# A change to a kernel

A Trainium2 kernel in Tile. Each change is traced through the code before it is run; then its result is given, and at the end why.

## The inputs

From the reference program:

~~~python
D_MODEL = 1024
BATCH = 1
SEQ = 1024
DEPTH = 2
MLA_HEADS = 8
QK_NOPE_DIM = 128
QK_ROPE_DIM = 64
V_HEAD_DIM = 128
Q_LORA_RANK = 384
KV_LORA_RANK = 256
ROPE_THETA = 10000.0
Q_BLOCK = 128
FOURIER_GROUPS = 4
FOURIER_GROUP_DIM = 128
FOURIER_WIDTH = FOURIER_GROUPS * FOURIER_GROUP_DIM
EVEN_IN_WIDTH = Q_LORA_RANK + KV_LORA_RANK + QK_ROPE_DIM + FOURIER_WIDTH
EVEN_MIX_WIDTH = MLA_HEADS * V_HEAD_DIM + FOURIER_WIDTH
SGU_CHUNK = 128
SGU_GROUPS = 8
SGU_WIDTH = 2 * D_MODEL
SGU_GROUP_DIM = SGU_WIDTH // SGU_GROUPS
D_FF = ((8 * D_MODEL + 3 * 256 - 1) // (3 * 256)) * 256
N_EVEN = (DEPTH + 1) // 2
N_ODD = DEPTH // 2
DN_ALPHA = (2 * DEPTH) ** 0.25
DN_BETA = (8 * DEPTH) ** -0.25
LN_EPS = 1e-5
RMS_EPS = 1e-6
kernel_name = "hybrid_mla_fnet_sgu_deepnorm_encoder"
_drawn_inputs = setup_inputs
def setup_inputs(seed: int = 0) -> dict:
    key = jax.random.key(seed)
    ks = jax.random.split(key, 24)
    def nrm(k, shape, scale):
        return jax.random.normal(k, shape, jnp.float32) * scale
    def gain(k, shape):
        return 1.0 + 0.02 * jax.random.normal(k, shape, jnp.float32)
    def small(k, shape):
        return 0.02 * jax.random.normal(k, shape, jnp.float32)
    E, O, L = N_EVEN, N_ODD, DEPTH
    return {
        "x": jax.random.normal(ks[0], (BATCH, SEQ, D_MODEL), jnp.float32),
        "even_w_in": nrm(ks[1], (E, D_MODEL, EVEN_IN_WIDTH), D_MODEL ** -0.5),
        "even_q_norm": gain(ks[2], (E, Q_LORA_RANK)),
        "even_w_uq": nrm(ks[3], (E, Q_LORA_RANK, MLA_HEADS * (QK_NOPE_DIM + QK_ROPE_DIM)), Q_LORA_RANK ** -0.5),
        "even_kv_norm": gain(ks[4], (E, KV_LORA_RANK)),
        "even_w_uk": nrm(ks[5], (E, KV_LORA_RANK, MLA_HEADS * QK_NOPE_DIM), KV_LORA_RANK ** -0.5),
        "even_w_uv": nrm(ks[6], (E, KV_LORA_RANK, MLA_HEADS * V_HEAD_DIM), KV_LORA_RANK ** -0.5 * DN_BETA),
        "even_w_out": nrm(ks[7], (E, EVEN_MIX_WIDTH, D_MODEL), EVEN_MIX_WIDTH ** -0.5 * DN_BETA),
        "odd_w_in": nrm(ks[8], (O, D_MODEL, 2 * SGU_WIDTH), D_MODEL ** -0.5),
        "odd_sgu_norm_g": gain(ks[9], (O, SGU_WIDTH)),
        "odd_sgu_norm_b": small(ks[10], (O, SGU_WIDTH)),
        "odd_w_spatial": nrm(ks[11], (O, SGU_GROUPS, SGU_CHUNK, SGU_CHUNK), SGU_CHUNK ** -0.5),
        "odd_b_spatial": gain(ks[12], (O, SGU_GROUPS, SGU_CHUNK)),
        "odd_w_out": nrm(ks[13], (O, SGU_WIDTH, D_MODEL), SGU_WIDTH ** -0.5 * DN_BETA),
        "mix_ln_g": gain(ks[14], (L, D_MODEL)),
        "mix_ln_b": small(ks[15], (L, D_MODEL)),
        "ffn_w_gate": nrm(ks[16], (L, D_MODEL, D_FF), D_MODEL ** -0.5),
        "ffn_w_up": nrm(ks[17], (L, D_MODEL, D_FF), D_MODEL ** -0.5 * DN_BETA),
        "ffn_w_down": nrm(ks[18], (L, D_FF, D_MODEL), D_FF ** -0.5 * DN_BETA),
        "ffn_ln_g": gain(ks[19], (L, D_MODEL)),
        "ffn_ln_b": small(ks[20], (L, D_MODEL)),
    }
def setup_inputs(seed=0):
    import zlib
    import numpy as np
    out = dict(_drawn_inputs(seed))
    spreads = {}
    factors = {'even_q_norm': 8.0,
     'even_w_uq': 5.425,
     'even_kv_norm': 8.0,
     'even_w_uk': 5.743,
     'even_w_uv': 4.923,
     'odd_sgu_norm_g': 8.0,
     'odd_sgu_norm_b': 8.0,
     'odd_b_spatial': 8.0}
    for name, (base, spread) in spreads.items():
        noise = np.random.default_rng([zlib.crc32(name.encode()), seed]).standard_normal(out[name].shape)
        drawn = base * np.exp(spread * noise) if base else spread * noise
        out[name] = __import__('jax').numpy.asarray(drawn.astype(out[name].dtype))
    for name, factor in factors.items():
        out[name] = (out[name] * factor).astype(out[name].dtype)
    return out
~~~

## The kernel

This version passes the check below. Parts that the changes do not touch are left out, as marked.

~~~python
import math
from contextlib import ExitStack
import numpy as np
import concourse.bass as bass
import concourse.tile as tile
from concourse import mybir
from concourse.masks import make_identity
F32 = mybir.dt.float32
F32R = mybir.dt.float32r
AF = mybir.ActivationFunctionType
ALU = mybir.AluOpType
AX = mybir.AxisListType
P = 128
D = 1024
S = 1024
NT = S // P
HEADS = 8
QL = 384
KVL = 256
NOPE = 128
ROPE = 64
FG = 4
FD = 128
DFF = 2816
SGU = 2048
ALPHA = 4.0 ** 0.25
LN_EPS = 1e-5
RMS_EPS = 1e-6
SCALE = (NOPE + ROPE) ** -0.5
# ... lines 30 to 58 left out
    def cols(w, width=P, kn=8):
        k, n = w.shape
        w = w.reshape(k // (kn * P), kn, P, n // width, width).transpose(3, 0, 2, 1, 4)
        return c(w.reshape(-1, P, kn * width))
# ... lines 63 to 99 left out
class Trunk:
    def __init__(self, tc, aps, out):
        self.tc, self.nc, self.a, self.out = tc, tc.nc, aps, out
        self.uid = 0
    def name(self, s):
        self.uid += 1
        return f"{s}{self.uid}"
    def pool(self, name, side, bufs=1):
        return self.tc.tile_pool(name=self.name(name), bufs=bufs, side=side, reuse_waits="tile")
    def shift(self, pool, n):
        self.nc.gpsimd.memset(pool.tile([P, n // 4], F32, tag=self.name("pad"), name=self.name("pad"), bufs=1), 0.0)
    def sub(self, out, a, b):
        self.nc.vector.tensor_tensor(out, a, b, op=ALU.subtract)
    def split(self, hi, lo, src):
        a = self.nc.scalar.copy(hi, src)
        return a.ins, self.nc.vector.tensor_tensor(lo, src, hi.bitcast(F32), op=ALU.subtract).ins
    def mm3(self, ps, l, r, start, stop, skip=False):
        (lh, ll), (rh, rl) = l, r
        mm = self.nc.tensor.matmul
        mm(ps, lh, rh, start=start, stop=False, skip_group_check=skip)
        mm(ps, lh, rl, start=False, stop=False, skip_group_check=skip)
        mm(ps, ll, rh, start=False, stop=stop, skip_group_check=skip)
    def mm_bank(self, shape=(P, 512)):
        return self.ps.tile(list(shape), F32, tag="mm", name=self.name("mm"), bufs=4)
    def s_bank(self, shape=(P, 2, 512)):
        return self.ps.tile(list(shape), F32, tag="S", name=self.name("S"), bufs=2)
    def raw_tile(self):
        pool, bufs = self.rcycle[self.rcount % len(self.rcycle)]
        self.rcount += 1
        return pool.tile([P, 1024], F32, tag="raw", name=self.name("raw"), bufs=bufs)
    def raw(self, src):
        r = self.raw_tile()[:, :src.shape[1]]
        self.last_x = self.nc.sync.dma_start(r, src).ins
        return r
    def unit(self, src, kn=None):
        r = self.raw(src)
        n = src.shape[1]
        hi, lo = (t[:, :n] for t in self.wpair())
        self.split(hi, lo, r)
        if kn is None:
            return hi, lo
        return tuple(t.rearrange("p (k c) -> p k c", k=kn) for t in (hi, lo))
    def open_weights(self, es, raw, split):
        self.wp = es.enter_context(self.pool("wts", "left"))
        self.wbufs = raw, split
        self.rcycle, self.rcount = [(self.wp, raw)], 0
        self.less_weights()
    def more_weights(self):
        n = self.wbufs[1]
        self.wcycle, self.wcount = [(self.wx, 1)] + [(self.wp, n)] * n, 0
    def less_weights(self):
        self.wcycle, self.wcount = [(self.wp, self.wbufs[1])], 0
    def wpair(self):
        pool, bufs = self.wcycle[self.wcount % len(self.wcycle)]
        self.wcount += 1
        return tuple(pool.tile([P, 1024], F32R, tag=t, name=self.name(t), bufs=bufs) for t in ("whi", "wlo"))
    def xT_tiles(self, pool):
        return [tuple(pool.tile([P, 8, 512], F32R, tag=f"x{h}{b}", name=self.name("xT")) for h in "hl") for b in range(2)]
    def projT(self, ps, u, xT, tb, off=0, kn=8, width=P):
        hi, lo = u
        xh, xl = xT[tb]
        for k in range(kn):
            c = slice(off, off + width)
            self.mm3(ps, (hi[:, k, c], lo[:, k, c]), (xh[:, k, :], xl[:, k, :]), k == 0, k == kn - 1)
    def rstd_of(self, out, var, eps, mul=None):
        nc = self.nc
        n = out.shape[1]
        if mul is None:
            nc.vector.tensor_scalar(out, var, eps, None, op0=ALU.add)
        else:
            nc.vector.tensor_scalar(out, var, mul, eps, op0=ALU.mult, op1=ALU.add)
        nc.gpsimd.tensor_tensor(out, out, self.mhalf[:, :n], op=ALU.pow)
    def norm_of(self, x):
        nc = self.nc
        st = self.small.tile([P, 2, 6], F32, tag="st", name=self.name("st"))
        mv = self.small.tile([P, 2], F32, tag="mv", name=self.name("mv"))
        rs = self.small.tile([P, 1], F32, tag="rs", name=self.name("rs"))
        for c in range(2):
            nc.vector.bn_stats(st[:, c, :], x[:, c * 512:(c + 1) * 512])
        nc.vector.bn_aggr(mv, st)
        self.rstd_of(rs, mv[:, 1:2], LN_EPS)
        return mv, rs
    def run(self):
        tc, nc, a = self.tc, self.nc, self.a
        with ExitStack() as top:
            dr = top.enter_context(tc.tile_pool(name="dram", bufs=1, space=bass.MemoryType.DRAM))
# ... lines 186 to 188 left out
            self.ident = cp.tile([P, P], F32, name="ident")
            make_identity(nc, self.ident)
            self.ones = cp.tile([P, P], F32, name="ones")
            nc.vector.memset(self.ones, 1.0)
            nc.scalar.copy(self.small.tile([P, 1], F32, tag="nm", name="warm"), self.ones[:, 0:1])
            self.mhalf = cp.tile([P, 8], F32, name="mhalf")
            nc.vector.memset(self.mhalf, -0.5)
            D_ = lambda n, s, k: [dr.tile(s, F32, name=f"{n}{i}") for i in range(k)]
# ... lines 197 to 199 left out
            def stage(n, W, H):
                k = len(W) // 2
                self.stage[n] = {"W": W, "H": H, **{x: D_(f"{n}{x}_", [P, D], k) for x in ("SA", "SB", "TA", "TB")}}
# ... lines 203 to 209 left out
            with ExitStack() as fs:
                self.ps = fs.enter_context(tc.tile_pool(name="psum", bufs=2, space=bass.MemoryType.PSUM, reuse_waits="tile"))
                self.even_front(mix)
            with ExitStack() as ms:
                self.pb = ms.enter_context(tc.tile_pool(name="psumb", bufs=1, space=bass.MemoryType.PSUM, reuse_waits="tile"))
# ... lines 215 to 218 left out
                self.xo = tuple(xp.tile([P, 5, 2, 4, 256], F32R, name=f"xo{x}") for x in "hl")
# ... lines 220 to 224 left out
                def pre(l):
                    self.less_weights()
                    w0[l] = [self.right_operands(*gate_up(l)(0))]
                    self.more_weights()
                    rest = self.early_operands(*gate_up(l)(1))
                    w0[l].append((next(rest), rest))
                def pre_v():
                    self.less_weights()
                    w0["v"] = self.v_begin(0)
                    self.more_weights()
                G = self.stage
# ... lines 236 to 244 left out
    LO, HI = slice(0, 512), slice(512, 1024)
    def bank(self, i, shape=(P, 512)):
        return self.pb.tile(list(shape), F32, tag=f"b{i}", name=self.name("b"), bufs=1)
    def m_tile(self, tag, shape=(P, 1024), bufs=None):
        bufs = {"x": 5, "y": 2, "q": 2}.get(tag, bufs)
        return self.mp.tile(list(shape), F32, tag=tag, name=self.name(tag), bufs=bufs)
    def behind(self, *marks):
        es = ExitStack()
        for m in marks:
            if m is not None:
                es.enter_context(self.tc.issue_after(m))
        return es
    def page_sums(self, r0, r1, p0, p1):
        tt, lo, hi = self.nc.vector.tensor_tensor, self.LO, self.HI
        tt(r1[:, hi], p0[:, hi], p1[:, hi], op=ALU.add)
        tt(r0[:, hi], p0[:, lo], p0[:, hi], op=ALU.subtract)
        tt(r0[:, lo], r1[:, hi], p0[:, lo], op=ALU.subtract)
        tt(r1[:, lo], p1[:, lo], r0[:, lo], op=ALU.subtract)
    def weight_sums(self, r0, r1):
        tt, lo, hi = self.nc.vector.tensor_tensor, self.LO, self.HI
        tt(r0[:, lo], r0[:, hi], r0[:, lo], op=ALU.subtract)
        tt(r0[:, hi], r1[:, hi], r0[:, hi], op=ALU.subtract)
        tt(r1[:, hi], r1[:, hi], r0[:, lo], op=ALU.subtract)
        tt(r1[:, lo], r1[:, hi], r1[:, lo], op=ALU.subtract)
    def job(self, st, m, pages, tile=None):
        nc = self.nc
        r0, r1 = (tile or self.raw_tile)(), (tile or self.raw_tile)()
        for r, s in zip((r0, r1), st["H" if pages else "W"][2 * m:2 * m + 2]):
            nc.gpsimd.dma_start(r, s)
        def finish(mark):
            with self.behind(mark):
                self.page_sums(r0, r1, r0, r1) if pages else self.weight_sums(r0, r1)
            for r, d in zip((r0, r1), "SA SB".split() if pages else "TA TB".split()):
                nc.gpsimd.dma_start(st[d][m], r)
        return finish
    def direct(self, st, m, p0, p1, tile):
        r0, r1 = tile(), tile()
        self.page_sums(r0, r1, p0, p1)
        self.nc.gpsimd.dma_start(st["SA"][m], r0)
        self.nc.gpsimd.dma_start(st["SB"][m], r1)
    def left(self, o):
        return [x[:, o] for x in self.xa] if o < 2 else [x[:, o - 2] for x in self.xo]
    def operand(self, o, s):
        return [x[:, s // 2, :, s % 2 * P:(s % 2 + 1) * P] for x in self.left(o)]
    def turned(self, z, banks, tile, gT, bT):
        nc = self.nc
        w = tile.rearrange("p (k c) -> p k c", k=8)
        pss = [self.bank(i, (P, 4, P)) for i in banks]
        for k in range(8):
            nc.tensor.transpose(pss[k // 4][:, k % 4, :], z[:, k * P:(k + 1) * P], self.ident)
        for k in range(8):
            nc.scalar.activation(w[:, k, :], pss[k // 4][:, k % 4, :], AF.Identity, bias=bT[:, k:k + 1], scale=gT[:, k:k + 1])
        return w[:, 0:4, :], w[:, 4:8, :]
    def turned_two(self, zs, tiles, gT, bT):
        nc = self.nc
        ws = [t.rearrange("p (k c) -> p k c", k=4) for t in tiles]
        pss = [self.bank(i, (P, 2, 256)) for i in range(4)]
        for k in range(8):
            for i, z in enumerate(zs):
                nc.tensor.transpose(pss[k // 2][:, k % 2, i * P:(i + 1) * P], z[:, k * P:(k + 1) * P], self.ident)
        for k in range(8):
            nc.scalar.activation(ws[k // 4][:, k % 4, :], pss[k // 2][:, k % 2, :], AF.Identity, bias=bT[:, k:k + 1], scale=gT[:, k:k + 1])
        return ws
    def source(self, st, p, m):
        lo, hi = self.LO, self.HI
        h0, h1, w0, w1 = st["H"][2 * m], st["H"][2 * m + 1], st["W"][2 * m], st["W"][2 * m + 1]
        sa, sb, ta, tb = (st[n][m] for n in ("SA", "SB", "TA", "TB"))
        return {1: (h0[:, lo], w0[:, lo]), 2: (h1[:, lo], w1[:, lo]), 3: (sb[:, lo], w1[:, hi]), 4: (h1[:, hi], tb[:, lo]),
                5: (sb[:, hi], ta[:, lo]), 6: (sa[:, lo], tb[:, hi]), 7: (sa[:, hi], ta[:, hi])}[p]
    def stream(self, st, p, ms, raws, pairs):
        out = []
        for side in range(2):
            r, (h, l) = raws(), pairs()
            n = 512 * len(ms)
            for i, m in enumerate(ms):
                sp = self.nc.sync.dma_start(r[:, i * 512:(i + 1) * 512], self.source(st, p, m)[side]).ins
            self.marks = (sp, *self.split(h[:, :n], l[:, :n], r[:, :n]))
            out.append((h, l))
        return out
    def groups(self, st):
        M = len(st["W"]) // 2
        return [[0]] * (M % 2) + [[m, m + 1] for m in range(M % 2, M, 2)]
    def lead(self, st, n):
        self.ahead = [self.stream(st, 1, g, self.raw_tile, self.wpair) for g in self.groups(st)[:n]]
    def reduce(self, st, resid, rgb, ln, keep, pre=None, left=()):
        nc, a = self.nc, self.a
        lo, hi = self.LO, self.HI
        left = list(left)
        M = len(st["W"]) // 2
# ... lines 334 to 341 left out
        def pairs():
            count[0] += 1
            return cells[(count[0] - 1) % len(cells)]
        raws = lambda: rx.tile([P, D], F32, tag="rx", name=self.name("rx"), bufs=6)
        tmp = lambda: rx.tile([P, D], F32, tag="gb", name=self.name("gb"), bufs=2)
        if keep is not None:
            gT, bT = (self.m_tile(x, (P, 8), 2) for x in ("gT", "bT"))
            nc.gpsimd.dma_start(gT, a["ln_gT"][ln[0], ln[1]])
            nc.gpsimd.dma_start(bT, a["ln_bT"][ln[0], ln[1]])
        token = lambda half, s: s // 2 * 4 + half * 2 + s % 2
        xt = {(1, s): self.m_tile("x") for s in range(4)}
        for s, tag in enumerate("xqqy"):
            xt[0, s] = self.m_tile(tag)
        ops, acc, stats, kept = {(1, g): o for g, o in enumerate(self.ahead)}, {}, {}, {}
        def load(p, g):
            if (p, g) not in ops:
                ops[p, g] = self.stream(st, p, groups[g], raws, pairs)
        def mm(p, g, s):
            if p in (6, 7):
                acc[p, s] = acc[1 if p == 6 else 6, s]
            elif (p, s) not in acc:
                acc[p, s] = self.bank((4 if p in (1, 3) else 0) + s)
            (hh, hl), (uh, ul) = ops[p, g]
            for i, m in enumerate(groups[g]):
                c, r = slice(i * 512 + s * P, i * 512 + (s + 1) * P), slice(i * 512, (i + 1) * 512)
                self.mm3(acc[p, s], (hh[:, c], hl[:, c]), (uh[:, r], ul[:, r]), m == 0 and p not in (6, 7), m == M - 1, p in (6, 7))
        def add(half, s, c, p, first=False, op=ALU.add):
            x = xt[half, s][:, c]
            if first:
                nc.vector.scalar_tensor_tensor(x, x, ALPHA, acc[p, s], ALU.mult, op)
            else:
                nc.vector.tensor_tensor(x, x, acc[p, s], op=op)
        def residual(half):
            for s in range(4):
                nc.gpsimd.dma_start(xt[half, s], resid[token(half, s)])
        def gained(half, s):
            if rgb is not None:
                x = xt[half, s]
                with self.behind(self.marks[2]):
                    nc.vector.tensor_tensor(x, x, rg, op=ALU.mult)
                    nc.vector.tensor_tensor(x, x, rb, op=ALU.add)
        def stat(half, s, c):
            if (half, s) not in stats:
                stats[half, s] = self.small.tile([P, 2, 6], F32, tag="st", name=self.name("st"))
            nc.vector.bn_stats(stats[half, s][:, c, :], xt[half, s][:, c * 512:(c + 1) * 512])
        def norm(half, s):
            x, t = xt[half, s], token(half, s)
            mv = self.small.tile([P, 2], F32, tag="mv", name=self.name("mv"))
            rs = self.small.tile([P, 1], F32, tag="rs", name=self.name("rs"))
            nc.vector.bn_aggr(mv, stats.pop((half, s)))
            self.rstd_of(rs, mv[:, 1:2], LN_EPS)
            if keep is not None:
                nc.vector.tensor_scalar(x, x, mv[:, 0:1], rs, op0=ALU.subtract, op1=ALU.mult)
                nc.gpsimd.dma_start(keep[t], x)
                return
            w = 512 if (half, s) == (0, 3) else D
            for c in range(0, D, w):
                c = slice(c, c + w)
                nc.vector.scalar_tensor_tensor(x[:, c], x[:, c], mv[:, 0:1], fg[:, c], ALU.subtract, ALU.mult)
                nc.vector.scalar_tensor_tensor(x[:, c], x[:, c], rs, fb[:, c], ALU.mult, ALU.add)
                nc.sync.dma_start(self.out[0, t * P:(t + 1) * P, c], x[:, c])
        def turn1(s):
            if keep is None:
                return
            l, h = self.turned(xt[1, s], (0, 1) if s % 2 == 0 else (2, 3), self.m_tile("yxxx"[s]), gT, bT)
            self.split(*self.operand(self.A22, s), h)
            nc.vector.tensor_tensor(h, l, h, op=ALU.add)
            self.split(*self.operand(self.S1, s), h)
            kept[1, s] = l, h
        def turn0(q):
            ws = self.turned_two([xt[0, 2 * q + i] for i in range(2)], [self.m_tile("xq"[q]) for _ in range(2)], gT, bT)
            for o, w in zip((self.A11, self.A12), ws):
                self.late = self.split(*(x[:, q] for x in self.left(o)), w)[1]
            for i in range(2):
                kept[0, 2 * q + i] = tuple(w[:, :, i * P:(i + 1) * P] for w in ws)
        def sums(s):
            (a11, a12), (a21, s1) = kept[0, s], kept[1, s]
            self.sub(s1, s1, a11)
            self.split(*self.operand(self.S2, s), s1)
            self.sub(a12, a12, s1)
            self.split(*self.operand(self.S4, s), a12)
            self.sub(a21, a11, a21)
            self.split(*self.operand(self.S3, s), a21)
        def normed1(s):
            for c in range(2):
                stat(1, s, c)
            norm(1, s)
        def spread(jobs, k, of):
            i0, i1 = len(jobs) * k // of, len(jobs) * (k + 1) // of
            for j in jobs[i0:i1]:
                j()
        slots = range(4)
        for p in (1, 5, 6, 4, 7, 2):
            for g in range(n):
                load(p, g)
                if p == 1 and g == 1:
                    load(1, 2)
                    if rgb is not None:
                        rg, rb = (self.bcast(tmp(), a["ln_" + x][rgb[0], rgb[1]]) for x in "gb")
                    residual(0)
                    last = self.job(st, M - 1, True) if st is self.stage["mix"] else None
                if p == 5 and g == 0:
                    residual(1)
                if p == 6 and g == 0 and keep is None:
                    fg, fb = (self.bcast(self.raw_tile(), a["ln_" + x][ln[0], ln[1]]) for x in "gb")
                if p == 4 and g == 0 and pre is not None:
                    with self.behind(*self.marks):
                        pre()
                if p in (1, 5) and g > 1:
                    spread([lambda s=s: gained(p == 5, s) for s in slots], g - 2, n - 2)
                if p == 2:
                    spread([lambda s=s: normed1(s) for s in slots], g, n)
                for s in slots:
                    mm(p, g, s)
                    if p == 1 and s % 2 == 1 and left:
                        left.pop(0)()
                    if g == n - 1:
                        if p == 1:
                            add(0, s, lo, p, True)
                        elif p == 5:
                            add(0, s, hi, p, True)
                            add(1, s, hi, p, True)
                        elif p == 6:
                            add(0, s, hi, p)
                        elif p == 4:
                            add(1, s, lo, p, True, ALU.subtract)
                        elif p == 7:
                            add(1, s, lo, p)
                            add(1, s, hi, p)
                        else:
                            add(0, s, lo, p)
                            stat(0, s, 0)
                if (p, g) == (5, 0) and last is not None:
                    last(self.marks[2])
        assert not left
        for g in range(n):
            load(3, g)
            if g < n - 2:
                for s in slots:
                    mm(3, g, s)
                spread([lambda s=s: turn1(s) for s in slots], g, n - 2)
        for s in slots:
            for g in (n - 2, n - 1):
                mm(3, g, s)
            add(0, s, hi, 3)
            stat(0, s, 1)
            norm(0, s)
# ... lines 489 to 491 left out
        self.xa = tuple(xa.tile([P, 2, 2, 4, 256], F32R, name=self.name("xa" + x)) for x in "hl")
        def all_sums():
            with self.behind(self.late):
                for s in slots:
                    sums(s)
        return [lambda q=q: turn0(q) for q in range(2)], all_sums
    def bcast(self, t, src):
        self.nc.sync.dma_start(t, src.partition_broadcast(P))
        return t
    def right_operands(self, w1, w2):
        g, u = self.raw(w1), self.raw(w2)
        v = self.raw_tile()
        lo, hi = self.LO, self.HI
        out, pairs = {}, [self.wpair() for _ in range(4)]
        def cells(i, src, *names):
            h, l = pairs[i]
            w = 512 * len(names)
            self.split(h[:, :w], l[:, :w], src)
            for i, n in enumerate(names):
                out[n] = tuple(x[:, i * 512:(i + 1) * 512].rearrange("p (k c) -> p k c", k=4) for x in (h, l))
        self.sub(v[:, hi], u[:, lo], g[:, lo])
        cells(1, g, "b11", "b21")
        self.sub(g[:, lo], u[:, hi], u[:, lo])
        self.sub(u[:, lo], u[:, hi], v[:, hi])
        self.sub(v[:, lo], u[:, lo], g[:, hi])
        cells(0, v, "t4", "t1")
        cells(2, u, "t2", "b22")
        cells(3, g[:, lo], "t3")
        return out
    def early_operands(self, w1, w2):
        g, u = self.raw(w1), self.raw(w2)
        v = self.raw_tile()
        lo, hi = self.LO, self.HI
        out = {}
        def cells(src, *names):
            h, l = self.wpair()
            w = 512 * len(names)
            self.split(h[:, :w], l[:, :w], src)
            for i, n in enumerate(names):
                out[n] = tuple(x[:, i * 512:(i + 1) * 512].rearrange("p (k c) -> p k c", k=4) for x in (h, l))
# ... lines 532 to 542 left out
    def seven(self, w, banks, tiles, emit):
        nc = self.nc
        def prod(ps, r, o, start):
            bh, bl = w[r]
            ps = ps.rearrange("p (b c) -> p b c", b=2)
            for k in range(4):
                self.mm3(ps, (bh[:, k, :], bl[:, k, :]), [x[:, :, k, :] for x in self.left(o)], start and k == 0, k == 3, not start)
        def kept(ps, t, i):
            t = t[:, i * 512:(i + 1) * 512]
            nc.scalar.copy(t, ps)
            return t
        E = self.bank(banks[0])
        prod(E, "t4", self.A22, True)
        k1 = self.m_tile(tiles[0])
        p4 = kept(E, k1, 0)
        yield
        B = self.bank(banks[1])
        prod(B, "t1", self.S1, True)
        p5 = kept(B, k1, 1)
        yield
        A = self.bank(banks[2])
        prod(A, "b11", self.A11, True)
        yield
        C = self.bank(banks[3])
        prod(C, "b21", self.A12, True)
        k2 = self.m_tile(tiles[1])
        p1 = kept(A, k2, 0)
        emit(0, 0, C, p1, ALU.add)
        yield
        prod(A, "t2", self.S2, False)
        u2 = kept(A, k2, 1)
        yield
        prod(B, "b22", self.S4, False)
        emit(0, 1, B, u2, ALU.add)
        yield
        prod(A, "t3", self.S3, False)
        emit(1, 0, A, p4, ALU.subtract)
        emit(1, 1, A, p5, ALU.add)
        yield
    def go(self, g, n=7):
        for _ in range(n):
            next(g)
    def ffn(self, w0, weights, st, pend):
# ... lines 586 to 588 left out
        def unit(j, w, tiles="yy"):
            sg = {}
            def emit(half, col, ps, sb, op):
                if col == 0:
                    self.last_v = nc.vector.tensor_tensor(sb, ps, sb, op=op).ins
                    nc.scalar.activation(sb, sb, AF.Silu)
                    sg[half] = sb
                    return
                if j not in page:
                    page[j] = self.m_tile("x")
                h = page[j][:, half * 512:(half + 1) * 512]
                self.last_v = nc.vector.tensor_tensor(h, ps, sb, op=op).ins
                nc.vector.tensor_tensor(h, h, sg[half], op=ALU.mult)
            return self.seven(w, sets[j % 2], tiles, emit)
        tile = lambda: self.m_tile("x")
        def store(j):
            nc.gpsimd.dma_start(st["H"][j], page[j])
            if j % 2 == 1:
                self.direct(st, j // 2, page.pop(j - 1), page.pop(j), tile)
# ... lines 608 to 621 left out
        for j in range(2, 22):
            u = unit(j, self.right_operands(*weights(j)))
            job = self.job(st, jobs.pop(0), False, lambda: self.m_tile("q")) if j % 2 == 0 or j == 21 else None
            self.go(u, 4)
            if job is not None:
                job(self.last_v)
            if j == 21:
                self.lead(st, 2)
# ... lines 630 to 635 left out
        def cell(n, src):
            h, l = self.wpair()
            self.split(h, l, src)
            w[n] = tuple(x.rearrange("p (k c) -> p k c", k=4) for x in (h, l))
# ... lines 640 to 653 left out
    def v_begin(self, pi):
        cells = self.v_cells(pi)
        return cells, next(cells)
    def spatial(self, vw, st, pend):
        nc, a = self.nc, self.a
        tile = lambda: self.m_tile("x")
        with ExitStack() as es:
            sp = es.enter_context(self.pool("stat", "right"))
            vst = sp.tile([P, NT, 8, 6], F32, name="vst")
            bk = [4, 5, 6, 7, 0, 1, 2, 3]
            for pi in range(4):
                self.v_pair(pi, vw if pi == 0 else self.v_begin(pi), vst, pend if pi == 0 else None, bk, lambda: [self.job(st, pi * 2 + i, False, tile) for i in range(2)])
                bk = [bk[i] for i in (6, 7, 0, 1, 2, 3, 4, 5)]
            self.less_weights()
            mv, rstd, ogT, obT = (self.m_tile(n, s, 1) for n, s in (("vmv", (P, NT, 2)), ("vrs", (P, NT)), ("og", (P, 16)), ("ob", (P, 16))))
            shift = self.small.tile([P, NT], F32, tag="ms", name="vshift")
            for t, n in ((ogT, "o_gT"), (obT, "o_bT")):
                nc.gpsimd.dma_start(t, a[n])
            vx = [self.wx.tile([P, 1024], F32R, tag=t, name=self.name(t), bufs=1).bitcast(F32) for t in ("whi", "wlo")]
            vts = [vx[i // 2][:, i % 2 * 512:(i % 2 + 1) * 512] for i in range(4)]
            wsT, BB = self.m_tile("q", (P, 8, P)), self.m_tile("q", (P, 8, P))
            nc.gpsimd.dma_start(wsT.rearrange("p g q -> p (g q)"), a["o_ws"])
            def stats():
                for t in range(NT):
                    nc.vector.bn_aggr(mv[:, t, :], vst[:, t].rearrange("p g s -> p (g s)"))
                self.rstd_of(rstd, mv[:, :, 1], LN_EPS)
                nc.vector.tensor_tensor(shift, mv[:, :, 0], rstd, op=ALU.mult)
                nc.vector.tensor_scalar(shift, shift, -1.0, None, op0=ALU.mult)
            def biases(i):
                bs = self.raw_tile()[:, :512]
                nc.sync.dma_start(bs, a["o_bs"][i * 512:(i + 1) * 512].partition_broadcast(P))
                ws = self.bank(2 + i, (P, 4, P))
                nc.tensor.matmul(ws, self.ones, wsT[:, i * 4:i * 4 + 4, :], start=True, stop=True)
                bs = bs.rearrange("p (g q) -> p g q", g=4)
                for j in range(8):
                    nc.vector.scalar_tensor_tensor(BB[:, j, :], ws[:, j // 2, :], obT[:, i * 8 + j:i * 8 + j + 1], bs[:, j // 2, :], ALU.mult, ALU.add)
            jobs = [(g, jj, half) for g in range(8) for jj in range(2) for half in range(2)]
            pg = {}
            def load(n):
                if n < len(jobs):
                    g, jj, half = jobs[n]
                    vt = vts[n % 4].rearrange("p (b s c) -> p b s c", b=2, s=2)
                    vd = self.vd[g].rearrange("p (b h s) c -> p b h s c", b=2, h=2)
                    for b in range(2):
                        nc.gpsimd.dma_start(vt[:, b], vd[:, b, half, :, jj * P:(jj + 1) * P])
            def normed(n):
                if n >= len(jobs):
                    return
                g, jj, half = jobs[n]
                vt = vts[n % 4].rearrange("p (b s c) -> p b s c", b=2, s=2)
                with self.tc.issue_after(self.last_a):
                    for s in range(4):
                        t = s // 2 * 4 + half * 2 + s % 2
                        vz = vt[:, s // 2, s % 2, :]
                        nc.scalar.activation(vz, vz, AF.Identity, bias=shift[:, t:t + 1], scale=rstd[:, t:t + 1])
            def mixed(n):
                normed(n + 1)
                g, jj, half = jobs[n]
                j = 2 * g + jj
                ss = self.bank(2 + n % 2, (P, 4, P))
                vt = vts[n % 4].rearrange("p (s c) -> p s c", s=4)
                for s in range(4):
                    nc.tensor.matmul(ss[:, s, :], vt[:, s, :], wsT[:, g, :], start=True, stop=True)
                nc.vector.scalar_tensor_tensor(vt, ss, ogT[:, j:j + 1], BB[:, j % 8, :].unsqueeze(1).broadcast_to([P, 4, P]), ALU.mult, ALU.add)
                u = pg[j][:, half * 512:(half + 1) * 512]
                nc.vector.tensor_tensor(u, u, vts[n % 4], op=ALU.mult)
                load(n + 4)
                c = slice(half * 512, (half + 1) * 512)
                nc.gpsimd.dma_start(st["H"][j][:, c], pg[j][:, c])
            def summed(g, *marks):
                p0, p1 = pg.pop(2 * g), pg.pop(2 * g + 1)
                with self.behind(*marks):
                    self.page_sums(p0, p1, p0, p1)
                nc.gpsimd.dma_start(st["SA"][g], p0)
                nc.gpsimd.dma_start(st["SB"][g], p1)
            for g in range(8):
                w = self.right_operands(a["o_u"][2 * g], a["o_u"][2 * g + 1])
                for i in range(2):
                    pg[2 * g + i] = self.m_tile("x")
                def emit(half, col, ps, sb, op, g=g):
                    u = pg[2 * g + col][:, half * 512:(half + 1) * 512]
                    self.last_v = nc.vector.tensor_tensor(u, ps, sb, op=op).ins
                    self.last_a = nc.scalar.activation(u, u, AF.Gelu).ins
                unit = self.seven(w, [(4, 5, 6, 7, 0, 1)[(g * 4 + i) % 6] for i in range(4)], "yy", emit)
                for i in range(7):
                    self.go(unit, 1)
                    if g == 0 and i == 3:
                        stats()
                        biases(0)
                        for n in range(4):
                            load(n)
                    if g == 0 and i == 6:
                        normed(0)
                    if g > 0 and i in (0, 1, 3, 5):
                        mixed((g - 1) * 4 + (0, 1, 1, 2, 2, 3)[i])
                    if g > 1 and i == 0:
                        summed(g - 2, self.last_v)
                    if g == 4 and i == 6:
                        biases(1)
                    if g == 7 and i == 3:
                        self.lead(st, 1)
                    if g == 7 and i == 6:
                        mixed(28)
            return [lambda: mixed(29), lambda: (summed(6, self.marks[2]), mixed(30)), lambda: mixed(31), lambda: summed(7, self.marks[2])]
    def v_pair(self, pi, cells, vst, pend, bk, jobs):
        nc = self.nc
        s = {}
        cells, w = cells
        def new(n, b):
            s[n, b] = self.bank(bk["EBAC".index(n) * 2 + b])
            return s[n, b]
        def prod(ps, r, o, b, start):
            bh, bl = w[r]
            xh, xl = self.left(o)
            for i in range(2):
                c = slice(i * P, (i + 1) * P)
                for k in range(4):
                    for m, (l, r) in enumerate(((xh, bh), (xh, bl), (xl, bh))):
                        nc.tensor.matmul(ps[:, i * 256:(i + 1) * 256], l[:, b, k, c], r[:, k, :], start=start and k == 0 and i == 0 and m == 0,
                                         stop=k == 3 and i == 1 and m == 2, skip_group_check=True)
        def kept(ps, n, tag, b):
            if b == 0:
                s[n] = self.m_tile(tag)
            s[n, b] = s[n][:, b * 512:(b + 1) * 512]
            nc.scalar.copy(s[n, b], ps)
        def emit(half, col, b, ps, vo, op):
            g, t0 = pi * 2 + col, b * 4 + half * 2
            self.last_v = nc.vector.tensor_tensor(vo, ps, vo, op=op).ins
            nc.scalar.activation(vo, vo, AF.Gelu)
            for i in range(2):
                nc.vector.bn_stats(vst[:, t0 + i, g, :], vo[:, i * 256:(i + 1) * 256])
            nc.gpsimd.dma_start(self.vd[g][:, t0:t0 + 2, :], vo.rearrange("p (t c) -> p t c", t=2))
        for n in (4, 5, 1, 2, 6, 3, 7):
            if n in (6, 3):
# ... lines 788 to 790 left out
            if n == 3:
                for j in jobs:
                    j(self.last_v)
            for b in range(2):
                if pend is not None and b == 0 and n in (4, 5):
                    pend[0][n - 4]()
                if n == 4:
                    prod(new("E", b), "t4", self.A22, b, True)
                    kept(s["E", b], "p4", "y", b)
                elif n == 5:
                    prod(new("B", b), "t1", self.S1, b, True)
                    kept(s["B", b], "p5", "y", b)
                elif n == 1:
                    prod(new("A", b), "b11", self.A11, b, True)
                elif n == 2:
                    prod(new("C", b), "b21", self.A12, b, True)
                    kept(s["A", b], "p1", "q", b)
                    emit(0, 0, b, s["C", b], s["p1", b], ALU.add)
                elif n == 6:
                    prod(s["A", b], "t2", self.S2, b, False)
                    kept(s["A", b], "u2", "q", b)
# ... lines 812 to 820 left out
    def even_front(self, mix):
        nc, a = self.nc, self.a
        col = lambda i: self.unit(a["w_in"][i], 8)
        with ExitStack() as keep:
            cn = keep.enter_context(self.pool("cn", "left"))
            rc = cn.tile([P, S], F32, name="rope_c")
            rs = cn.tile([P, S], F32, name="rope_s")
            pair = lambda n: (cn.tile([P, S], F32R, name=n + "h"), cn.tile([P, S], F32R, name=n + "l"))
# ... lines 829 to 831 left out
            gq = cn.tile([P, 3], F32, name="gq")
            gkv = cn.tile([P, 2], F32, name="gkv")
            with ExitStack() as fs:
                self.shift(fs.enter_context(self.pool("top", "right")), 224)
                fp = fs.enter_context(self.pool("fefo", "left"))
                fe = [fp.tile([P, 512], F32, name=f"fe{i}") for i in range(FG)]
                fo = [fp.tile([P, 512], F32, name=f"fo{i}") for i in range(FG)]
                f512 = fp.tile([P, FG], F32, name="f512")
                chan = fp.tile([P, 2, 66], F32, name="chan")
                with ExitStack() as es:
# ... lines 842 to 844 left out
                    craw = lambda: rp.tile([P, S], F32, tag="craw", name=self.name("craw"), bufs=3)
                    def load_x(tb, kc):
                        r = self.raw(a["xT"][tb, kc]) if tb else craw()
                        if tb == 0:
                            nc.sync.dma_start(r, a["xT"][tb, kc])
                        r = r.rearrange("p (k c) -> p k c", k=2)
                        hi, lo = xT[tb]
                        k = slice(kc * 2, kc * 2 + 2)
                        self.split(hi[:, k, :], lo[:, k, :], r)
# ... lines 854 to 895 left out
                    def fold(g, between=None):
                        u = col(6 + g)
                        up = rp.tile([P, 512], F32, tag="fr", name=self.name("fr"), bufs=2)
# ... lines 899 to 911 left out
                    def q_latent(i):
                        u = col(3 + i)
                        qr.append(craw())
                        for tb in range(2):
                            ps = self.mm_bank()
                            self.projT(ps, u, xT, tb)
                            nc.scalar.copy(qr[i][:, tb * 512:(tb + 1) * 512], ps)
# ... lines 919 to 935 left out
    def rotate_a(self, pool, ps):
        nc = self.nc
        t = pool.tile([P, 512], F32, tag="rt", name=self.name("rt"))
        w = pool.tile([P, 512], F32, tag="rw", name=self.name("rw"))
        nc.scalar.copy(t, ps)
        for b in range(4):
            nc.sync.dma_start(w[b * 32:(b + 1) * 32, :], t[(b ^ 1) * 32:((b ^ 1) + 1) * 32, :])
        return t, w
    def rotate_b(self, tw, c, s):
        nc = self.nc
        t, w = tw
        nc.vector.tensor_tensor(t, t, c, op=ALU.mult)
        nc.gpsimd.tensor_tensor(w, w, s, op=ALU.mult)
        nc.vector.tensor_tensor(t, t, w, op=ALU.add)
        return t
    def rotate(self, pool, ps, c, s):
        return self.rotate_b(self.rotate_a(pool, ps), c, s)
    def rms(self, craw, gain, dst, rp):
        nc, n = self.nc, len(craw)
        ms = self.mm_bank((P, NT, 2))
        for tb in range(2):
            c = slice(tb * 512, (tb + 1) * 512)
            sq = [rp.tile([P, 512], F32, tag="sq", name=self.name("sq"), bufs=2) for _ in range(2)]
# ... lines 959 to 965 left out
        msb = self.small.tile([P, NT], F32, tag="ms", name=self.name("msb"))
        self.rstd_of(msb, ms[:, :, 0], RMS_EPS, mul=1.0 / (n * P))
        dgs = [rp.tile([P, 4, P], F32, tag=t, name=self.name("dg")) for t in ("rt", "rw")]
# ... lines 969 to 979 left out
    def fourier(self, fe, fo, f512, chan, mix):
        nc, a = self.nc, self.a
        H = FD // 2
        with ExitStack() as es:
            self.shift(es.enter_context(self.pool("gap", "right")), 96)
            gp = es.enter_context(self.pool("gf", "right"))
            T = lambda shape, dt, name: gp.tile(shape, dt, name=self.name(name))
# ... lines 987 to 1056 left out
            for i in range(2):
                for j in range(2):
                    y = gp.tile([P, S], F32, tag="yT", name=self.name("yT"), bufs=3)
# ... lines 1060 to 1073 left out
    def attention(self, cq, ckv, kr, rc, rs, mix):
        nc, a = self.nc, self.a
        with ExitStack() as es:
# ... lines 1077 to 1080 left out
            def T(shape, dt, tag, bufs=1):
                n = pads.pop(tag, 0)
                if n:
                    self.shift(ap, n)
                return ap.tile(shape, dt, tag=tag, name=self.name(tag), bufs=bufs)
            def weights(hp):
                st[hp] = {"ur": self.unit(a["w_uqr"][hp], 3), "un": self.unit(a["w_uqn"][hp], 3), "ukv": self.unit(a["w_ukv"][hp], 2)}
            def up(ps, u, n, c, src, tb):
                s = slice(tb * 512, (tb + 1) * 512)
                for k in range(n):
                    self.mm3(ps, (u[0][:, k, c], u[1][:, k, c]), (src[k][0][:, s], src[k][1][:, s]), k == 0, k == n - 1)
            def rope(hp, tb):
                d = st[hp]
                if tb == 0:
                    d["qs"] = [T([P, S], F32R, "qs", 3) for h in range(2)]
                s = slice(tb * 512, (tb + 1) * 512)
                ps = self.mm_bank()
                up(ps, d["ur"], 3, slice(0, P), cq, tb)
                d["rot"] = self.rotate_a(ap, ps)
            def rope2(hp, tb):
                d = st[hp]
                s = slice(tb * 512, (tb + 1) * 512)
                rr = self.rotate_b(d["rot"], rc[:, s], rs[:, s])
                lo = d["rot"][1]
                for h in range(2):
                    p = slice(h * 64, (h + 1) * 64)
                    qs = d["qs"][h]
                    self.split(qs[p, s], lo[p, :], rr[p, :])
                    o = slice((1 - h) * 64, (2 - h) * 64)
                    nc.sync.dma_start(qs.bitcast(F32)[o, s], lo[p, :])
            def qk(hp, h, which, tb):
                d = st[hp]
                if tb == 0:
                    d[which, h] = tuple(T([P, S], F32R, f"{which}{x}{h}") for x in "hl")
                s = slice(tb * 512, (tb + 1) * 512)
                c = slice(h * P, (h + 1) * P)
                ps = self.mm_bank()
                if which == "q":
                    up(ps, d["un"], 3, c, cq, tb)
                else:
                    up(ps, d["ukv"], 2, c, ckv, tb)
                self.split(d[which, h][0][:, s], d[which, h][1][:, s], ps)
# ... lines 1123 to 1136 left out
            def scores(hp, h, qt):
# ... lines 1138 to 1145 left out
                nm = self.small.tile([P, 1], F32, tag="nm", name=self.name("nm"))
                den = self.small.tile([P, 1], F32, tag="den", name=self.name("den"))
# ... lines 1148 to 1167 left out
            def pv(hp, h, qb):
                d = st[hp]
                page, pt = T([P, 256], F32, "page"), d.pop(("ptr", h, qb))
                ps = self.mm_bank((P, 256))
                vh, vl = d["v"][h]
                for kt in range(NT):
                    ph, pl = (t[:, kt % 4, :] for t in pt[kt // 4])
                    self.mm3(ps, (vh[:, kt, :], vl[:, kt, :]), (ph, pl), kt == 0, kt == NT - 1)
                nc.scalar.copy(page, ps)
                o = qb % 2 * 512 + qb // 2 * 256
                nc.sync.dma_start(mix[hp * 2 + h][:, o:o + 256], page)
            def front(hp):
                qks = [lambda tb=tb, w=w: qk(hp, 0, w, tb) for w in "qk" for tb in range(2)]
                return [lambda: rope(hp, 0), qks[0], lambda: rope2(hp, 0), lambda: rope(hp, 1), qks[1], lambda: rope2(hp, 1), qks[2], qks[3]] + [lambda t=t: val(hp, t) for t in range(4)]
            def back(hp):
                return [lambda tb=tb, w=w: qk(hp, 1, w, tb) for w in "qk" for tb in range(2)]
# ... lines 1184 to 1215 left out
def trunk(tc, aps, out):
    Trunk(tc, aps, out).run()
def kernel(**inputs):
    import concourse.bacc as bacc
    from concourse.bass_utils import run_bass_kernel_spmd
    nc = bacc.Bacc("TRN2", target_bir_lowering=False, num_devices=1)
    arrays = {**layouts(inputs), **tables()}
    aps = {n: nc.dram_tensor(n, v.shape, mybir.dt.from_np(v.dtype), kind="ExternalInput").ap() for n, v in arrays.items()}
    out = nc.dram_tensor("out", (1, S, D), F32, kind="ExternalOutput").ap()
    with tile.TileContext(nc) as tc:
        trunk(tc, aps, out)
    r = run_bass_kernel_spmd(nc, [arrays], core_ids=[0])
    return r.results[0]["out"]
~~~

## The check

Each version is built for the chip and then run in the instruction-level simulator with its race detector on. The run must end, and the outputs must be finite and agree with the reference within bounds. A version can fail by a data race, a semaphore race, a deadlock, NaN or inf, wrong values, a read of memory that it has not written, or a refusal by the build. The simulator fills memory that was never written with NaN and refuses most reads of bytes that still belong to an earlier tile. Tile gives a tile its slot at its first write; tiles of one tag take their slots in the order in which the code first writes them, while other ready work may be reordered; a deadlock over slots is found when the kernel is built.

## Change 1, to the kernel above

~~~diff
--- before.py
+++ after.py
@@ -371,9 +371,10 @@
                 nc.vector.scalar_tensor_tensor(x, x, ALPHA, acc[p, s], ALU.mult, op)
             else:
                 nc.vector.tensor_tensor(x, x, acc[p, s], op=op)
-        def residual(half):
-            for s in range(4):
-                nc.gpsimd.dma_start(xt[half, s], resid[token(half, s)])
+        def residual(half, s):
+            with self.behind(self.marks[2]):
+                nc.vector.memset(xt[half, s][:, 0:1], 0.0)
+            nc.gpsimd.dma_start(xt[half, s], resid[token(half, s)])
         def gained(half, s):
             if rgb is not None:
                 x = xt[half, s]
@@ -438,17 +439,27 @@
                     load(1, 2)
                     if rgb is not None:
                         rg, rb = (self.bcast(tmp(), a["ln_" + x][rgb[0], rgb[1]]) for x in "gb")
-                    residual(0)
                     last = self.job(st, M - 1, True) if st is self.stage["mix"] else None
-                if p == 5 and g == 0:
-                    residual(1)
+                if p == 1 and 0 < g < 3:
+                    for s in (2 * g - 2, 2 * g - 1):
+                        residual(0, s)
+                if (p == 1 and g == n - 1) or (p == 5 and g == 0):
+                    for s in (0, 1) if p == 1 else (2, 3):
+                        residual(1, s)
                 if p == 6 and g == 0 and keep is None:
                     fg, fb = (self.bcast(self.raw_tile(), a["ln_" + x][ln[0], ln[1]]) for x in "gb")
                 if p == 4 and g == 0 and pre is not None:
                     with self.behind(*self.marks):
                         pre()
-                if p in (1, 5) and g > 1:
-                    spread([lambda s=s: gained(p == 5, s) for s in slots], g - 2, n - 2)
+                if p == 1 and g > 1:
+                    spread([lambda s=s: gained(0, s) for s in slots], g - 2, n - 1)
+                if p == 5 and g == 0:
+                    spread([lambda s=s: gained(0, s) for s in slots], n - 2, n - 1)
+                if p == 5 and g > 0:
+                    spread([lambda s=s: gained(1, s) for s in slots], g - 1, n - 1)
+                if (p, g) == (5, 1):
+                    for s in slots:
+                        add(0, s, lo, 1, True)
                 if p == 2:
                     spread([lambda s=s: normed1(s) for s in slots], g, n)
                 for s in slots:
@@ -456,9 +467,7 @@
                     if p == 1 and s % 2 == 1 and left:
                         left.pop(0)()
                     if g == n - 1:
-                        if p == 1:
-                            add(0, s, lo, p, True)
-                        elif p == 5:
+                        if p == 5:
                             add(0, s, hi, p, True)
                             add(1, s, hi, p, True)
                         elif p == 6:
@@ -666,7 +675,6 @@
                 bk = [bk[i] for i in (6, 7, 0, 1, 2, 3, 4, 5)]
             self.less_weights()
             mv, rstd, ogT, obT = (self.m_tile(n, s, 1) for n, s in (("vmv", (P, NT, 2)), ("vrs", (P, NT)), ("og", (P, 16)), ("ob", (P, 16))))
-            shift = self.small.tile([P, NT], F32, tag="ms", name="vshift")
             for t, n in ((ogT, "o_gT"), (obT, "o_bT")):
                 nc.gpsimd.dma_start(t, a[n])
             vx = [self.wx.tile([P, 1024], F32R, tag=t, name=self.name(t), bufs=1).bitcast(F32) for t in ("whi", "wlo")]
@@ -677,8 +685,6 @@
                 for t in range(NT):
                     nc.vector.bn_aggr(mv[:, t, :], vst[:, t].rearrange("p g s -> p (g s)"))
                 self.rstd_of(rstd, mv[:, :, 1], LN_EPS)
-                nc.vector.tensor_tensor(shift, mv[:, :, 0], rstd, op=ALU.mult)
-                nc.vector.tensor_scalar(shift, shift, -1.0, None, op0=ALU.mult)
             def biases(i):
                 bs = self.raw_tile()[:, :512]
                 nc.sync.dma_start(bs, a["o_bs"][i * 512:(i + 1) * 512].partition_broadcast(P))
@@ -701,11 +707,11 @@
                     return
                 g, jj, half = jobs[n]
                 vt = vts[n % 4].rearrange("p (b s c) -> p b s c", b=2, s=2)
-                with self.tc.issue_after(self.last_a):
+                with self.tc.issue_after(self.last_v):
                     for s in range(4):
                         t = s // 2 * 4 + half * 2 + s % 2
                         vz = vt[:, s // 2, s % 2, :]
-                        nc.scalar.activation(vz, vz, AF.Identity, bias=shift[:, t:t + 1], scale=rstd[:, t:t + 1])
+                        nc.vector.tensor_scalar(vz, vz, mv[:, t, 0:1], rstd[:, t:t + 1], op0=ALU.subtract, op1=ALU.mult)
             def mixed(n):
                 normed(n + 1)
                 g, jj, half = jobs[n]
@@ -718,14 +724,10 @@
                 u = pg[j][:, half * 512:(half + 1) * 512]
                 nc.vector.tensor_tensor(u, u, vts[n % 4], op=ALU.mult)
                 load(n + 4)
-                c = slice(half * 512, (half + 1) * 512)
-                nc.gpsimd.dma_start(st["H"][j][:, c], pg[j][:, c])
-            def summed(g, *marks):
-                p0, p1 = pg.pop(2 * g), pg.pop(2 * g + 1)
-                with self.behind(*marks):
-                    self.page_sums(p0, p1, p0, p1)
-                nc.gpsimd.dma_start(st["SA"][g], p0)
-                nc.gpsimd.dma_start(st["SB"][g], p1)
+                if half == 1:
+                    nc.gpsimd.dma_start(st["H"][j], pg[j])
+                    if jj == 1:
+                        self.direct(st, g, pg.pop(j - 1), pg.pop(j), self.raw_tile)
             for g in range(8):
                 w = self.right_operands(a["o_u"][2 * g], a["o_u"][2 * g + 1])
                 for i in range(2):
@@ -733,7 +735,7 @@
                 def emit(half, col, ps, sb, op, g=g):
                     u = pg[2 * g + col][:, half * 512:(half + 1) * 512]
                     self.last_v = nc.vector.tensor_tensor(u, ps, sb, op=op).ins
-                    self.last_a = nc.scalar.activation(u, u, AF.Gelu).ins
+                    nc.scalar.activation(u, u, AF.Gelu)
                 unit = self.seven(w, [(4, 5, 6, 7, 0, 1)[(g * 4 + i) % 6] for i in range(4)], "yy", emit)
                 for i in range(7):
                     self.go(unit, 1)
@@ -746,15 +748,11 @@
                         normed(0)
                     if g > 0 and i in (0, 1, 3, 5):
                         mixed((g - 1) * 4 + (0, 1, 1, 2, 2, 3)[i])
-                    if g > 1 and i == 0:
-                        summed(g - 2, self.last_v)
                     if g == 4 and i == 6:
                         biases(1)
                     if g == 7 and i == 3:
                         self.lead(st, 1)
-                    if g == 7 and i == 6:
-                        mixed(28)
-            return [lambda: mixed(29), lambda: (summed(6, self.marks[2]), mixed(30)), lambda: mixed(31), lambda: summed(7, self.marks[2])]
+            return [lambda n=n: mixed(n) for n in range(28, 32)]
     def v_pair(self, pi, cells, vst, pend, bk, jobs):
         nc = self.nc
         s = {}
~~~

### Trace

**Step 1. The hunks.**
- `residual(half, s)`: one tile per call. A DVE `memset` of column 0 behind `self.marks[2]`, then the gpsimd DMA. Tags x, q, q, y.
- `reduce` loop: residual(0, ·) at p=1, g=1 and g=2. residual(1, 0..1) at p=1, g=n-1, and (1, 2..3) at p=5, g=0. `gained` is re-spread.
- `add(0, s, lo, 1, True)` moves from the end of p=1 to (5,1). PSUM banks b4..b7.
- `spatial`: `shift` (tag ms) goes. `normed` moves from ScalarE to a DVE `tensor_scalar` with `mv[:, t, 0:1]` and `rstd[:, t:t + 1]`, behind `last_v`.
- `mixed`: H is stored once per page. `summed` gives way to `self.direct(..., self.raw_tile)` (tag raw).
- `mixed(28)` moves into the returned list, which is now mixed(28)..mixed(31).

**Step 2. Is every residual tile loaded once, before use?** SGU: 16 pages, so M=8 and `groups` gives n=4. FFN: `range(2, 22)` ends at page 21, so M=11 and n=6. Mix: 8 heads plus 4 Fourier pages is M=6, n=3.
- n=3: g=1 loads (0,0),(0,1). g=2 loads (0,2),(0,3), then (1,0),(1,1) since g=n-1. (5,0) loads (1,2),(1,3).
- n=4 and n=6: the same, with (1,0),(1,1) at g=3 and g=5.

All eight are loaded. The DMA overwrites the memset column, and Tile tracks that write-after-write.

**Step 3. Is every tile gained exactly once, before its add?** `spread` cuts 4 jobs into n-1 parts.
- n=4, half 0: g=2 (k=0) gives s=0, g=3 (k=1) gives s=1, (5,0) (k=2) gives s=2,3.
- n=3: g=2 gives 0,1 and (5,0) gives 2,3.
- n=6: g=2 (k=0) gives none, g=3,4,5 give 0,1,2, and (5,0) gives 3.

Half 1 runs k=g-1 over g=1..n-1, complete before the adds that follow the last trip's `mm`. `rg` and `rb` are bound at (1,1), before the first call. Half 0's first add is at (5,1), after (5,0) has queued the last `gained`. Closed by these counts.

**Step 4. Does the late read of acc[1] still see only product 1?** p=1 uses `self.bank(4 + s)` and p=5 uses banks 0..3. The next writer of banks 4..7 is p=6, through `acc[p, s] = acc[1 if p == 6 else 6, s]`, without start. The add at (5,1) comes earlier in code, so p=6's first matmul waits for that read. The Trainium skill's PSUM page says a `first_mm` clears the bits of its own 2 KiB bank only, so p=5 leaves the bits of banks 4..7 set. p=6 therefore accumulates on product 1, and `add(0, s, hi, 6)` reads the intended sum. The lo and hi columns are scaled by ALPHA once each: lo at (5,1), hi at the end of p=5.

**Step 5. Does the DVE memset make a cycle over tag q?** In the SGU reduce, q has 2 slots, held by `wsT` and `BB` until mixed(31). xt[0,1] is first written at (1,1); mixed(30) and mixed(31) are popped later in that trip, at s=1 and s=3. The memset therefore waits for a matmul of mixed(31), which needs DVE `normed(31)` (queued by mixed(30)). In strict program order on DVE that would hang. The only edge that the code adds to the memset is `behind(self.marks[2])`, towards an earlier split. Nothing in mixed(30) or mixed(31) takes xt[0,1], and `normed` is behind only `last_v`, an emit of unit 7. With the slot absent the memset is not ready, and Tile may place the ready DVE work first. xt[0,2] at g=2 waits for BB likewise. No edge runs back from mixed(31) to either memset, so there is no cycle in the printed lines. The cells that load(1,1) and load(1,2) take are in left-out lines (334 to 341); even if they wait for `vts`, mixed(31) does not depend on them.

**Step 6. Tag x, 5 slots.** During unit g, pages 2g, 2g+1, 2g-2 and 2g-1 are live: four. Entering the SGU reduce, pages 12 to 15 hold four, and xt[0,0] takes the slot of an older page, freed by direct(5) at mixed(23). mixed(27) at g=7, i=5 frees 12 and 13 for xt[1,0] and xt[1,1] at g=3. mixed(31) at g=1 frees 14 and 15 for the last two. First writes in code order stay xt[0,0], xt[1,0..3]. For y, unit 7's two tiles are consumed before xt[0,3] needs a slot. FFN's pending pops are partly left out, but xt[0,0] is still first written at (1,1), as it was.

**Step 7. Tag raw.** At unit g, `right_operands` takes three, then `direct(g-1)` takes two at i=5. The sums read finished pages and the stores free both tiles; the next unit's loads follow. Does any held raw tile wait for a later one? `lead(st, 1)` takes two at g=7, i=3, freed by their splits, before direct(6). Its wpair cells are retained, but those are another tag. direct(7) comes in the reduce, where ordinary `stream` loads use `rx`. `job` and `fg` also call `raw_tile` from `reduce`, so the pool is used there already. No ring closes.

**Step 8. Page values and order.** Jobs per g run (0,0),(0,1),(1,0),(1,1). At half=1 both halves of page j have been multiplied; at jj=1 page j-1 is complete too, so `pg.pop(j - 1), pg.pop(j)` is (2g, 2g+1). `page_sums` into fresh tiles fills r1 hi, r0 hi, r0 lo, r1 lo, each read after it is written. H[12] and H[14], needed by load(1,3), are stored by mixed(25) and mixed(29), before that load in code. SB[7] is written at (1,1) and read from p=5 on.

**Step 9. New operands of `normed`.** `(x - mean) * rstd` equals the old `rstd * x - mean * rstd`. Both scalars are [P,1] fp32, the common dtype that the Trainium skill's VectorE page requires. `stats()` at g=0, i=3 writes mv and rstd before `normed(0)` at i=6. `last_v` exists by then. The in-place `vz` sits in SBUF at partition 0. `shift` and `last_a` have no printed reader left.

**Step 10. Tail list.** Four items against 2n=8 pops, two per trip: mixed(28) and (29) at g=0, (30) and (31) at g=1. `normed(28)` ran inside mixed(27). `n=n` binds each number, and both `load` and `normed` guard n ≥ 32. `assert not left` holds.

**Step 11. Forecast.** No fault was found. The riskiest new access is the DVE memset of xt[0,1] into wsT's slot; it closes because its only added edge is `with self.behind(self.marks[2])`, which holds back none of mixed(31). What remains is the scheduler's handling of that wait and the left-out pool lines. A pass is expected.

Verdict before the run: it passes the check (chance of passing: 80 in 100).

### Result

The version deadlocked.

~~~text
DeadlockException: Deadlock detected!
Tile gT2037_14843 (needed by I-14845, InstDMACopy from kernel.py::349) is waiting for a slot of tag 'gT' of pool 'main948' (bufs=2); all of that tag's slots are held by gT1524_9763, gT950_5614.
Tile bT2038_14844 (needed by I-14846, InstDMACopy from kernel.py::350) is waiting for a slot of tag 'bT' of pool 'main948' (bufs=2); all of that tag's slots are held by bT1525_9764, bT951_5615.
Tile whi1093_6791 (needed by I-6793, InstTensorCopy from kernel.py::114) is waiting for a slot of tag 'whi' of pool 'wts3' (bufs=4); all of that tag's slots are held by whi993_5989, whi995_5991, whi997_5993, whi999_5995.
Tile whi1114_6970 (needed by I-6977, InstTensorCopy from kernel.py::114) is waiting for a slot of tag 'whi' of pool 'wtx946' (bufs=1); all of that tag's slots are held by whi1004_6017.
Tile raw1110_6965 (needed by I-6966, InstDMACopy from kernel.py::132) is waiting for a slot of tag 'raw' of pool 'wts3' (bufs=3); all of that tag's slots are held by raw1001_6009, raw1002_6011, raw1109_6963.
Tile raw1129_7102 (needed by I-7103, InstDMACopy from kernel.py::132) is waiting for a slot of tag 'raw' of pool 'wtx946' (bufs=1); all of that tag's slots are held by raw1003_6013.
Tile st1022_6241 (needed by I-6242, InstBNStats from kernel.py::387) is waiting for a slot of tag 'st' of pool 'small2' (bufs=4); all of that tag's slots are held by st968_5711, st969_5720, st970_5729, st971_5738.
If the tiles on a line above must be live at the same time, raise bufs= for their tag or give some of them another tag.
  line 1223, in kernel: with tile.TileContext(nc) as tc:
~~~

## Trying a fix

The `st` line gives it: `st1022` waits while `st968` to `st971` hold all 4 slots. Deleting `if p == 1:` with its add also took product 1 out of the chain `if p == 5` ... `elif p == 7` ... `else:`, so p=1 falls into `else:`. It runs `add(0, s, lo, p)` unscaled and `stat(0, s, 0)`: the four consecutive tile names fit this, since `normed1` would put mv and rs names between. `stats` keeps these tiles until `norm(0, s)` in product 3. `normed1` of p=2 needs a fifth earlier, and `norm(0, s)` also needs p=2's sums. The whi, raw, gT and bT lines are likely consequences. The repair must restrict the last branch to product 2; more `st` slots would leave wrong statistics and a double add. No other printed chain has the slip.

~~~diff
--- before.py
+++ after.py
@@ -478,5 +478,5 @@
                             add(1, s, lo, p)
                             add(1, s, hi, p)
-                        else:
+                        elif p == 2:
                             add(0, s, lo, p)
                             stat(0, s, 0)
~~~

Product 1 now takes no branch at its last group; its only sum is `add(0, s, lo, 1, True)` at (5,1). The half-1 statistics release their four slots through `norm` before the half-0 ones start at the end of p=2, as in the kernel before the change. The patch adds no tile. What remains is what the early stop hid: the q slots behind `wsT` and `BB`, and `direct` taking raw tiles across the SGU reduce with its left-out pool lines. Chance of passing: 80 in 100.

The patched version passed the check.

The pass confirms that `elif p == 2:` cures the deadlock and that the values agree with the reference; the patched version was not run on a chip. It adds no order and gives up no part of the change. The wait on `wsT` and `BB` and the raw tiles of `direct` passed with it. That the whi, raw, gT and bT lines are consequences was only called likely; they are gone too.

## Why change 1 failed

The closing edge is the stated Tile rule that tiles of one tag are first written in code order: the "mv" tile of `norm(0, s)` follows that of `norm(1, s)`, whose `bn_aggr` needs the "st" tile that has no slot. Before the change the same `else:` was protected by the explicit `p == 1` arm. With free slots, the low columns would hold ALPHA*(x + acc) + acc where no gain applies (not run).

On a chip. The build stops while the instructions are being ordered, so no program exists and nothing reaches a chip.

The trace in hindsight. Step 4 missed the stray add; its argument about the banks holds. It followed the new `add(0, s, lo, 1, True)` at (5,1) and said "lo at (5,1), hi at the end of p=5", assuming that removing the `p == 1` arm left product 1 with no action. The ladder's end is printed in the first kernel; running it with p=1 and g=n-1 shows both calls.

Step 3's "Half 0's first add is at (5,1)" is false for the same reason, so its "Closed by these counts" does not stand: where `rgb` is given, some half-0 tiles are gained after the stray add. Step 1 listed the altered ladder only as a move of `add(0, s, lo, 1, True)`, and tag "st" was never counted.

The slot count of `small` is not printed in the kernel, but the wrong sum alone already refuted a pass. The patched version keeps the memset in wsT's slot that step 5 worried about, so that was no fault under this check. The counts of groups, loads and pops in steps 2, 3 and 10 hold.

To carry over. When a change deletes an arm of an if/elif ladder that ends in a bare `else`, run the ladder again with the deleted arm's value. Then recount the live tiles of every tag that the `else` body first writes.
